# A change to a kernel

A Trainium2 kernel in Tile. Each change is traced through the code before it is run; then its result is given, and at the end why.

## The inputs

From the reference program:

~~~python
D_MODEL = 1024
BATCH = 1
SEQ = 512
DEPTH = 1
MEM_LEN = 256
CONV_W = D_MODEL
CONV_K = 3
SB_HEADS = 8
SB_HEAD_DIM = 128
SB_W = SB_HEADS * SB_HEAD_DIM
Q_BLOCK = 128
X_HEADS = 4
X_HEAD_DIM = D_MODEL // X_HEADS
D_FF = 2816
RMS_EPS = 1e-6
PROJ_SIZES = (CONV_W, CONV_W, CONV_W, SB_W, SB_W, SB_W, D_MODEL, D_MODEL)
kernel_name = 'hybrid_conv_stickbreak_macaron_layer'
_drawn_inputs = setup_inputs
def setup_inputs(seed: int = 0) -> dict:
    key = jax.random.key(seed)
    ks = jax.random.split(key, 21)
    f32 = jnp.float32
    def dense(k, shape):
        return jax.random.normal(k, shape, f32) * (shape[0] ** -0.5)
    def gain(k):
        return 1.0 + 0.01 * jax.random.normal(k, (D_MODEL,), f32)
    return {
        'x': jax.random.normal(ks[0], (BATCH, SEQ, D_MODEL), f32),
        'mem': jax.random.normal(ks[1], (BATCH, MEM_LEN, D_MODEL), f32),
        'g_ffn1': gain(ks[2]),
        'w_ffn1_gu': dense(ks[3], (D_MODEL, 2 * D_FF)),
        'w_ffn1_down': dense(ks[4], (D_FF, D_MODEL)),
        'g_mix': gain(ks[5]),
        'w_in': dense(ks[6], (D_MODEL, sum(PROJ_SIZES))),
        'b_gate': 0.01 * jax.random.normal(ks[7], (2 * D_MODEL,), f32),
        'conv_w': jax.random.normal(ks[8], (CONV_K, CONV_W), f32) * (CONV_K ** -0.5),
        'w_conv_out': dense(ks[9], (CONV_W, D_MODEL)),
        'w_attn_out': dense(ks[10], (SB_W, D_MODEL)),
        'w_o': dense(ks[11], (D_MODEL, D_MODEL)),
        'g_cross': gain(ks[12]),
        'g_mem': gain(ks[13]),
        'w_cq': dense(ks[14], (D_MODEL, D_MODEL)),
        'w_ckv': dense(ks[15], (D_MODEL, 2 * D_MODEL)),
        'w_co': dense(ks[16], (D_MODEL, D_MODEL)),
        'g_ffn2': gain(ks[17]),
        'w_ffn2_gu': dense(ks[18], (D_MODEL, 2 * D_FF)),
        'w_ffn2_down': dense(ks[19], (D_FF, D_MODEL)),
        'g_final': gain(ks[20]),
    }
def setup_inputs(seed=0):
    import zlib
    import numpy as np
    out = dict(_drawn_inputs(seed))
    spreads = {}
    factors = {'g_ffn1': 8.0,
     'g_mix': 6.147,
     'b_gate': 33.378,
     'g_cross': 64.0,
     'g_mem': 64.0,
     'g_ffn2': 64.0,
     'g_final': 34.837}
    for name, (base, spread) in spreads.items():
        noise = np.random.default_rng([zlib.crc32(name.encode()), seed]).standard_normal(out[name].shape)
        drawn = base * np.exp(spread * noise) if base else spread * noise
        out[name] = __import__('jax').numpy.asarray(drawn.astype(out[name].dtype))
    for name, factor in factors.items():
        out[name] = (out[name] * factor).astype(out[name].dtype)
    return out
~~~

## The kernel

This version passes the check below. Parts that the changes do not touch are left out, as marked.

~~~python
from contextlib import ExitStack, contextmanager
import concourse.bass as bass
import concourse.tile as tile
from concourse import mybir
from concourse._compat import with_exitstack
from concourse.masks import make_identity
F32 = mybir.dt.float32
F32R = mybir.dt.float32r
I32 = mybir.dt.int32
AF = mybir.ActivationFunctionType
ALU = mybir.AluOpType
AX = mybir.AxisListType
P = 128
S = 512
D = 1024
KC = D // P
M = 256
FF = 2816
FC = FF // P
HEADS = 8
XH = 4
EPS = 1e-6
G_FFN1, G_MIX, G_CROSS, G_MEM, G_FFN2 = (8 * i for i in range(5))
B_GC, B_GS = 40, 48
CW = 56
NCONST = 80
BLOCKS = tuple((n, min(512, FF - n)) for n in range(0, FF, 512))
def _pairs():
    out = []
    for n, w in BLOCKS:
        c, m = n // P, w // P // 2
        out += [(c + j, c + m + j) for j in range(m)]
    return out
PAIRS = _pairs()
UP = (1, 2, 5, 3, 6, 7, 4)
DOWN = (1, 5, 6, 3, 7, 2, 4)
BANK = {1: "A", 2: "B", 3: "C", 4: "A", 5: "C", 6: "A", 7: "A"}
OPENS = (1, 2, 5)
SIDE = (1, 2, 4, 7, 6, 5, 3)
WIDE = 1408
AHEAD = 2
UNITS_AHEAD, LOADS_AHEAD = 4, 5
@with_exitstack
def layer_kernel(ctx, tc, xt, xr, memt, consts, g_final, w_gu1, w_dn1, w_dt1, w_qk, w_v, w_cx, w_cb, w_gate,
                 w_mix, w_o, w_ck, w_cv, w_cq, w_co, w_gu2, w_dn2, w_dt2, out):
    nc = tc.nc
    cpool = ctx.enter_context(tc.tile_pool(name="cpool", bufs=1))
    spool = ctx.enter_context(tc.tile_pool(name="spool", bufs=4))
    psum = ctx.enter_context(tc.tile_pool(name="psum", bufs=8, space=bass.MemoryType.PSUM))
    dram = ctx.enter_context(tc.tile_pool(name="dram", bufs=1, space=bass.MemoryType.DRAM))
    kept = ctx.enter_context(tc.tile_pool(name="kept", bufs=1))
    KEPT = dict(x1=((P, 1024), 4), whi=((P, 1024), 3), wlo=((P, 1024), 3), E=((P, 4, S), 2), A=((P, S), 8),
                first=((P, 1024), 2))
    pools = {}
    def kept_tile(tag, dt=F32):
        shape, n = KEPT[tag]
        return kept.tile(list(shape), dt, tag=tag, name=nm(tag), bufs=n)
    @contextmanager
    def phase(**bufs):
        with ExitStack() as s:
            for name, n in bufs.items():
                pools[name] = s.enter_context(tc.tile_pool(name=nm(name), bufs=n, reuse_waits="tile"))
            yield
    names = {}
    def nm(base):
        names[base] = names.get(base, 0) + 1
        return f"{base}{names[base]}"
    def act_tile(dt=F32):
        return pools["a"].tile([P, S], dt, tag="a", name=nm("a"))
    def front():
        out = [(kept_tile("A", F32R), kept_tile("A", F32R)) for _ in range(4)]
        for _ in range(2):
            t = kept_tile("E", F32R)
            out += [(t[:, 0, :], t[:, 1, :]), (t[:, 2, :], t[:, 3, :])]
        return out
    def wide_tile(dt=F32):
        return pools["a"].tile([P, WIDE], dt, tag="Z", name=nm("w"), bufs=3)
    def bank(shape=(P, S)):
        return psum.tile(list(shape), F32, tag="ps", name=nm("ps"))
    def zbank():
        return psum.tile([P, S], F32, tag="ps", name=nm("z"))
    cst = cpool.tile([P, NCONST], F32, name="cst")
    def col(base, i):
        return cst[:, base + i:base + i + 1]
    ident = cpool.tile([P, P], F32, name="ident")
    ones = cpool.tile([P, P], F32, name="ones")
    nc.gpsimd.memset(ones, 1.0)
    scratch = spool.tile([P, 1], F32, tag="scratch", name="scratch", bufs=1)
    nc.scalar.activation(scratch, ones[:, :1], AF.Copy)
    warm = zbank()
    for _ in range(8):
# ... lines 92 to 94 left out
    def dma(out_, in_, queue="sync", **kw):
        engine = getattr(nc, queue)
        if queue in last:
            with tc.issue_after(last[queue].ins):
                last[queue] = engine.dma_start(out=out_, in_=in_, **kw)
        else:
            last[queue] = engine.dma_start(out=out_, in_=in_, **kw)
    def mul(out_, a, b):
        nc.vector.tensor_tensor(out=out_, in0=a, in1=b, op=ALU.mult)
    def split_hi(hi, src, scale=None):
        if scale is None:
            nc.scalar.activation(hi, src, AF.Copy)
        else:
            nc.scalar.activation(hi, src, AF.Copy, scale=scale)
    def split_lo(lo, src, hi, scale=None):
        if scale is None:
            nc.vector.tensor_tensor(out=lo, in0=src, in1=hi.bitcast(F32), op=ALU.subtract)
        else:
            nc.vector.scalar_tensor_tensor(out=lo, in0=src, scalar=scale, in1=hi.bitcast(F32),
                                           op0=ALU.mult, op1=ALU.subtract)
    def split(src, scale=None, room=None):
        hi, lo = room or (act_tile(F32R), act_tile(F32R))
        split_hi(hi, src, scale)
        split_lo(lo, src, hi, scale)
        return hi, lo
    def split_narrow(src, scale=None):
        t = act_tile(F32R)
        hi, lo = t[:, :M], t[:, M:]
        split_hi(hi, src, scale)
        split_lo(lo, src, hi, scale)
        return hi, lo
    def split_some(src, c):
        hi = act_tile(F32R)
        lo = act_tile(F32R)
        split_hi(hi[:, c], src[:, c])
        split_lo(lo[:, c], src[:, c], hi[:, c])
        return hi, lo
    def mm3(ps, wh, wl, xh, xl, first, last, **kw):
        nc.tensor.matmul(ps, wh, xh, start=first, stop=False, **kw)
        nc.tensor.matmul(ps, wh, xl, start=False, stop=False, **kw)
        nc.tensor.matmul(ps, wl, xh, start=False, stop=last, **kw)
    prog = []
    def step(fn, block=None, half=0, width=P):
        prog.append((fn, block, half, width))
    def run():
# ... lines 140 to 145 left out
        def load():
            block = blocks[len(raws)]
            raws.append([])
            for half in range(2):
                raw = kept_tile("x1")
                dma(raw, block[:, half * 1024:(half + 1) * 1024])
                raws[-1].append(raw)
        def prepare(n):
            _, block, half, width = prog[n]
            at = next(i for i, b in enumerate(blocks) if b is block)
            while len(raws) < min(at + 2, len(blocks)):
                load()
            hi, lo = kept_tile("whi", F32R), kept_tile("wlo", F32R)
            src = raws[at][half]
            split_hi(hi, src)
            split_lo(lo, src, hi)
            parts[n] = tuple(t.rearrange("p (k c) -> p k c", c=width) for t in (hi, lo))
        ready = used = 0
        for n, (fn, block, _, _) in enumerate(prog):
# ... lines 165 to 174 left out
    held = []
    def evacuate(fn):
        if held:
            held.append(fn)
        else:
            fn()
    def hold():
        held.append(None)
    def release():
        fns = held[1:]
        held.clear()
        for fn in fns:
            fn()
    def tile_step(block, half, xs, evac, n=S, k0=0, ktot=KC, box=None):
        box = {} if box is None else box
        def fn(hi, lo):
            nk = hi.shape[1]
            if k0 == 0:
                box["ps"] = bank((P, n))
            ps = box["ps"]
            for k in range(nk):
                mm3(ps, hi[:, k, :], lo[:, k, :], *xs[k0 + k], k0 + k == 0, k0 + k == ktot - 1)
            if k0 + nk == ktot:
                evacuate(lambda: evac(ps))
        step(fn, block, half)
    def rows_steps(blocks, xs, ntok, evac):
        ps = {}
        for q in range(4):
            def fn(hi, lo, q=q):
                for t in range(ntok):
                    if q == 0:
                        ps[t] = bank()
                    c = slice(t * P, (t + 1) * P)
                    for k in range(2):
                        kk = 2 * q + k
                        xh, xl = xs[kk]
                        nc.tensor.matmul(ps[t], xh[:, c], hi[:, k, :], start=kk == 0, stop=False)
                        nc.tensor.matmul(ps[t], xh[:, c], lo[:, k, :], start=False, stop=False)
                        nc.tensor.matmul(ps[t], xl[:, c], hi[:, k, :], start=False, stop=kk == KC - 1)
                    if q == 3:
                        evacuate(lambda t=t: evac(t, ps[t]))
            step(fn, blocks[q // 2], q % 2, 512)
    class Norm:
        def __init__(self, n=S, room=act_tile):
            self.n, self.acc, self.room = n, None, room
        def square(self, h):
            sq = self.room()[:, :self.n]
            nc.scalar.activation(sq, h, AF.Square)
            return sq
        def add(self, h):
            sq = self.square(h)
            if self.acc is None:
                self.acc = sq
            else:
                nc.vector.tensor_tensor(out=self.acc, in0=self.acc, in1=sq, op=ALU.add)
        def reduce(self, last=None):
            nt = self.n // P
            ps = zbank()
            parts = [self.acc] if last is None else [self.acc, last]
            for part in parts:
                for t in range(nt):
                    nc.tensor.matmul(ps[:, t:t + 1], part[:, t * P:(t + 1) * P], ones[:, 0:1],
                                     start=part is self.acc and t == 0, stop=part is parts[-1],
                                     skip_group_check=True)
            self.newton(ps[:, :nt])
        def newton(self, sums):
            nt = self.n // P
            v = spool.tile([P, nt], F32, tag="nv", name=nm("nv"))
            nc.vector.tensor_scalar(out=v, in0=sums, scalar1=1.0 / D, scalar2=EPS, op0=ALU.mult, op1=ALU.add)
            yi = spool.tile([P, nt], I32, tag="nyi", name=nm("nyi"))
            nc.vector.tensor_scalar(out=yi, in0=v.bitcast(I32), scalar1=1, scalar2=None,
                                    op0=ALU.logical_shift_right)
            y0 = spool.tile([P, nt], I32, tag="ny0", name=nm("ny0"))
            nc.vector.tensor_scalar(out=y0, in0=yi, scalar1=-1.0, scalar2=float(0x5F3759DF),
                                    op0=ALU.mult, op1=ALU.add)
            y = y0.bitcast(F32)
            for _ in range(3):
                a = spool.tile([P, nt], F32, tag="na", name=nm("na"))
                nc.vector.scalar_tensor_tensor(out=a, in0=y, scalar=-0.5, in1=y, op0=ALU.mult, op1=ALU.mult)
                b = spool.tile([P, nt], F32, tag="nb", name=nm("nb"))
                nc.vector.tensor_tensor(out=b, in0=a, in1=v, op=ALU.mult)
                y2 = spool.tile([P, nt], F32, tag="ny", name=nm("ny"), bufs=8)
                nc.vector.scalar_tensor_tensor(out=y2, in0=b, scalar=1.5, in1=y, op0=ALU.add, op1=ALU.mult)
                y = y2
            self.cols = y
        def diagonal(self):
            self.dg = act_tile(F32R), act_tile(F32R)
            for t in range(self.n // P):
                hi, lo = (d[:, t * P:(t + 1) * P] for d in self.dg)
                y = self.cols[:, t:t + 1]
                nc.vector.tensor_scalar(out=hi, in0=ident, scalar1=y, scalar2=None, op0=ALU.mult)
                nc.vector.scalar_tensor_tensor(out=lo, in0=ident, scalar=y, in1=hi.bitcast(F32),
                                               op0=ALU.mult, op1=ALU.subtract)
        def spread(self, copy=None):
            ps = zbank()[:, :self.n]
            for i, d in enumerate(self.dg):
                nc.tensor.matmul(ps, ones_r, d[:, :self.n], start=i == 0, stop=i == 1)
            self.row = act_tile()[:, :self.n]
            if copy is None:
                nc.vector.tensor_copy(out=self.row, in_=ps)
            else:
                copy(self.row, ps)
        def spread_and_release(self):
            self.diagonal()
            self.spread()
            release()
    class Unit:
        def __init__(self, fn, need=-1, ready=lambda: True):
            self.fn, self.need, self.parts, self.ready = fn, need, None, ready
    class Plan:
        def __init__(self):
            self.steps, self.units, self.loads, self.loaded = [], [], [], 0
            self.behind = ()
        def step(self, fn):
            self.steps.append((fn, None))
        def load(self, fn):
            self.loads.append(fn)
            return len(self.loads) - 1
        def unit(self, fn, need, **kw):
            self.units.append(Unit(fn, need, **kw))
            return self.units[-1]
        def start_loads(self, upto):
            while self.loaded < min(upto, len(self.loads)):
                self.loads[self.loaded]()
                self.loaded += 1
        def run(self):
            made = 0
            place = {id(u): n for n, u in enumerate(self.units)}
            for fn, last in self.steps:
                if last is not None:
                    while made < min(place[id(last)] + 1 + UNITS_AHEAD, len(self.units)):
                        x = self.units[made]
                        if not x.ready():
                            break
                        self.start_loads(x.need + 1 + (LOADS_AHEAD if x.need not in (0, 1, 2, 3) else 2))
                        x.parts = x.fn()
                        made += 1
                fn()
    class Weights:
        STARTS = {"x1": 0, "x2": 3, "x3": 2}
        def __init__(self, plan, tiles, n, chain, tags):
            self.plan, self.src, self.n, self.t, self.at, self.chain, self.tags = plan, tiles, n, {}, {}, chain, tags
            self.size = [q[0].shape[-1] for q in tiles]
        def load(self, x, u):
            def fn():
                t = weight_tile(self.tags[x] + ("b" if u >= 4 and x != "x2" else ""))[:, :self.size[u]]
                dma(t, self.src[u][self.STARTS[x]], "gpsimd" if place in self.plan.behind else "sync")
                self.t[x, u] = t
            place = self.at[x, u] = self.plan.load(fn)
        EARLY = {1: ("x1", 1), 2: ("x2", None), 5: ("x1", "x3", "x1"), 3: ("x3", 1), 6: ("x1", "x1", "x2"),
                 7: ("x3", None), 4: ("x2", None)}
        LATE = {**EARLY, 2: ("x2", "x2", "x1"), 6: ("x1", None), 4: ("x1", None)}
        DMA_ONLY = {**EARLY, 5: ("x1", 2), 6: ("x1", 3), 4: ("x1", None)}
        def unit(self, i, u):
            tiles = [x for x in self.chain[i] if isinstance(x, str)]
            return self.plan.unit(lambda: self.make(i, u), max(self.at[x, u] for x in tiles))
        def make(self, i, u):
            x, *then = self.chain[i]
            x = self.t[x, u]
            parity["n"] += 1
            hi, lo = (weight_tile(tag + ("" if parity["n"] % 5 < 3 else "b"), F32R) for tag in ("whi", "wlo"))
            m = self.size[u]
            split_hi(hi[:, :m], x)
            split_lo(lo[:, :m], x, hi[:, :m])
            if len(then) == 2:
                src, dst = (self.t[k, u] for k in then)
                nc.vector.tensor_tensor(out=dst, in0=dst, in1=src, op=ALU.add)
            elif then[0] is not None:
                dma(x, self.src[u][then[0]], "gpsimd", accum_op=ALU.add)
            return [(hi[:, j:j + self.n], lo[:, j:j + self.n]) for j in range(0, m, self.n)]
    def mm_strassen(ps, sides, units, first, last, **kw):
        parts = [x for u in units for x in u.parts]
        for k, ((ah, al), (bh, bl)) in enumerate(zip(sides, parts)):
            nc.tensor.matmul(ps, ah, bh, start=first and k == 0, stop=False, **kw)
            nc.tensor.matmul(ps, ah, bl, start=False, stop=False, **kw)
            nc.tensor.matmul(ps, al, bh, start=False, stop=last and k == len(parts) - 1, **kw)
    xbufs = dict(x1b=2, x2=3, x3=4, x3b=2, whib=2, wlob=2)
    parity = {"n": 0}
    def weight_tile(tag, dt=F32):
        if tag in KEPT:
            return kept_tile(tag, dt)
        return pools["w"].tile([P, 1024], dt, tag=tag, name=nm(tag), bufs=xbufs[tag])
    def side_tile(dt=F32R, tag="side"):
        return pools["s"].tile([P, 1024], dt, tag=tag, name=nm("s"), bufs={"side": 8, "raw": 4}[tag])
    def up(g, r, w_gu, begin, source, norm):
        plan, parts = Plan(), {}
        plan.behind = (4, 5, 6, 7)
        spilled = [dram.tile([P, 7, min(4, len(PAIRS) - a), 256], F32, name=nm("spilled"))
                   for a in range(0, len(PAIRS), 4)]
        def half(t):
            return t.rearrange("p (k c) -> p k c", c=256)
        box = {}
        def operands():
            x = [kept_tile("E") for _ in range(2)]
            box["s3"], box["s4"] = x[0][:, :, 256:], x[1][:, :, :256]
            for k in range(2):
                src = source[:, 4 * k:4 * k + 4, :] if source is not None else x[k]
                box["a11" if k == 0 else "a12"], box["a21" if k == 0 else "a22"] = src[:, :, :256], src[:, :, 256:]
            return x
        def sums():
            a11, a21, a12, a22 = (box[k] for k in ("a11", "a21", "a12", "a22"))
            t, v, w = (half(side_tile(F32, "raw")) for _ in range(3))
            for k in range(4):
                nc.scalar.activation(t[:, k], a21[:, k], AF.Copy, scale=col(g, k))
            nc.gpsimd.tensor_tensor(out=box["s3"], in0=a11, in1=a21, op=ALU.subtract)
            for out_, x, g0, y, op in ((v, a22, 4, t, ALU.subtract), (w, a11, 0, v, ALU.add),
                                       (box["s4"], a12, 4, w, ALU.subtract)):
                for k in range(4):
                    nc.vector.scalar_tensor_tensor(out=out_[:, k], in0=x[:, k], scalar=col(g, g0 + k), in1=y[:, k],
                                                   op0=ALU.mult, op1=op)
            box.update(v=v, w=w)
        def make_side(i):
            if i == 5:
                sums()
            src, gains = {1: ("a11", 0), 2: ("a12", 4), 5: ("v", None), 3: ("s4", None), 6: ("w", None),
                          7: ("s3", 0), 4: ("a22", 4)}[i]
            src = box[src]
            hi, lo = (kept_tile("first", F32R), kept_tile("first", F32R)) if i == 1 else [
                side_tile(tag="raw" if i in (7, 4) else "side") for _ in range(2)]
            parts[i] = hi, lo
            if gains is None:
                sign = -1.0 if i in (3, 6) else None
                split_hi(half(hi), src, sign)
                split_lo(half(lo), src, half(hi), sign)
            else:
                for k in range(4):
                    gain = col(g, gains + k)
                    split_hi(half(hi)[:, k], src[:, k], gain)
                    split_lo(half(lo)[:, k], src[:, k], half(hi)[:, k], gain)
            if i == 5:
                norm()
        def evac_of(n):
            a = {}
            def copy(key, ps, scale=1.0, func=AF.Copy):
                a[key] = kept_tile("A")[:, :n]
                nc.scalar.activation(a[key], ps, func, scale=scale)
            def add(key, ps, op):
                nc.vector.tensor_tensor(out=a[key], in0=a[key], in1=ps, op=op)
            def gate(t):
                nc.vector.scalar_tensor_tensor(out=a["g", t], in0=a["g", t], scalar=r.cols[:, t:t + 1],
                                               in1=a.pop(("u", t)), op0=ALU.mult, op1=ALU.mult)
            def evac(i, t, ps):
                t2 = t + 2
                if i == 1:
                    copy(("g", t), ps)
                elif i == 2:
                    add(("g", t), ps, ALU.add)
                    nc.scalar.activation(a["g", t], a["g", t], AF.Silu, scale=r.cols[:, t:t + 1])
                elif i == 5:
                    copy(("u", t2), ps, -1.0)
                elif i == 3:
                    copy(("u", t), ps, -1.0)
                elif i == 6:
                    add(("u", t), ps, ALU.subtract)
                    gate(t)
                elif i == 7:
                    add(("u", t2), ps, ALU.subtract)
                elif i == 4:
                    copy(("g", t2), ps, r.cols[:, t2:t2 + 1], AF.Silu)
                    gate(t2)
            return a, evac
        def turn(a, j, m, place):
            e = kept_tile("E").rearrange("p k (a c) -> p (k a) c", c=256)
            for c, (chunk, order) in enumerate(((j, (2, 3, 0, 1)), (j + m, (0, 1, 2, 3)))):
                ps = bank()
                for n, t in enumerate(order):
                    nc.tensor.transpose(out=ps[:, n * P:(n + 1) * P], in_=a["g", t][:, chunk * P:(chunk + 1) * P],
                                        identity=ident)
                nc.scalar.activation(e[:, 2 * c:2 * c + 2, :].rearrange("p k c -> p (k c)"), ps, AF.Copy)
            nc.vector.tensor_tensor(out=e[:, 4:7:2, :], in0=e[:, 1:4:2, :],
                                    in1=e[:, 0:1, :].to_broadcast([P, 2, 256]), op=ALU.subtract)
            nc.vector.tensor_tensor(out=e[:, 5, :], in0=e[:, 6, :], in1=e[:, 1, :], op=ALU.add)
            nc.vector.tensor_tensor(out=e[:, 7, :], in0=e[:, 5, :], in1=e[:, 2, :], op=ALU.subtract)
            if place < len(PAIRS) - 1:
                nc.gpsimd.dma_start(out=spilled[place // 4][:, :, place % 4, :], in_=e[:, 1:, :])
            else:
                box["e"] = e
        place, late, row = 0, None, 0
        for b, (_, n) in enumerate(BLOCKS):
            per = 1024 // n
            units = 4 // per
            w = Weights(plan, [[w_gu[row + q * units + u] for q in range(4)] for u in range(units)], n,
                        Weights.EARLY if b else Weights.DMA_ONLY,
                        dict(x1="x2" if b == 1 else "x1", x2="x2" if b > 1 else "x1", x3="x3"))
            row += 4 * units
            for x in w.STARTS:
                for u in range(units):
                    w.load(x, u)
            a, evac = evac_of(n)
            turns = dict(zip((1, 2) if n == 512 else (2, 3), late)) if late is not None else {}
            if b == 0:
                plan.step(lambda: begin(plan, operands()))
            banks = {}
            def product(i, us, t, banks, n, evac):
                opens, name = i in OPENS, (BANK[i], t)
                if opens:
                    banks[name] = bank((P, n))
                ps = banks[name]
                sides = [tuple(x[:, k * 256 + t * P:k * 256 + (t + 1) * P] for x in parts[i]) for k in range(4)]
                mm_strassen(ps, sides, us, opens, True, skip_group_check=not opens)
                evac(i, t, ps)
            for p, i in enumerate(UP):
                if p in turns:
                    plan.step(turns[p])
                if b == 0:
                    plan.unit(lambda i=i: make_side(i), -1)
                us = [w.unit(i, u) for u in range(units)]
                for t in range(2):
                    plan.steps.append((lambda i=i, us=us, t=t, banks=banks, n=n, evac=evac:
                                       product(i, us, t, banks, n, evac), us[-1]))
            m = n // P // 2
            late = [lambda a=a, j=j, m=m, p=place + j: turn(a, j, m, p) for j in range(m)]
            place += m
        plan.run()
        def last_pair():
            late[0]()
            return box["e"]
        return spilled, last_pair
    def down(spilled, last_pair, res, w_dn, w_dt, before, done, between={}):
        plan, n, last = Plan(), len(PAIRS), {}
        tiles = [[w_dn[q * (n // 2) + u] for q in range(4)] for u in range(n // 2)] + [[w_dt[q] for q in range(4)]]
        w = Weights(plan, tiles, 512, Weights.LATE, dict(x1="x3", x2="x2", x3="x1"))
        banks = {}
        def side(i, a, m):
            box = {}
            def load():
                few = min(m, n - 1 - a)
                box["raw"] = side_tile(F32, "raw")[:, :few * 256]
                dma(box["raw"], spilled[a // 4][:, SIDE.index(i), :few, :].rearrange("p n c -> p (n c)"))
            def make():
                sign = -1.0 if i == 6 else None
                hi, lo = (side_tile(F32R)[:, :m * 256] for _ in range(2))
                few = box["raw"].shape[-1]
                split_hi(hi[:, :few], box["raw"], sign)
                split_lo(lo[:, :few], box["raw"], hi[:, :few], sign)
                if few < m * 256:
                    src = last["pair"][:, 1 + SIDE.index(i), :]
                    split_hi(hi[:, few:], src, sign)
                    split_lo(lo[:, few:], src, hi[:, few:], sign)
                return hi, lo
            return plan.unit(make, plan.load(load), ready=lambda: a + m < n or "pair" in last)
        def evac(i, t, ps):
            t2 = t + 2
            tok, half, f = {1: (t, 0, 0.5), 2: (t, 0, 0.5), 5: (t2, 1, -0.5), 3: (t, 1, -0.5), 6: (t, 1, -0.5),
                            7: (t2, 1, -0.5), 4: (t2, 0, 0.5)}[i]
            o = res(tok, half)
            nc.vector.scalar_tensor_tensor(out=o, in0=ps.rearrange("p (m c) -> p m c", c=P), scalar=f, in1=o,
                                           op0=ALU.mult, op1=ALU.add)
            done(i, t)
        def product(i, sd, us, a, m, t):
            opens, name = i in OPENS, (BANK[i], t)
            if opens and a == 0:
                banks[name] = bank()
            ps = banks[name]
            sides = [tuple(x[:, k * 256 + t * P:k * 256 + (t + 1) * P] for x in sd.parts) for k in range(m)]
            mm_strassen(ps, sides, us, opens and a == 0, a + m == n, skip_group_check=not opens)
            if a + m == n:
                evac(i, t, ps)
        cuts = list(range(0, n, 4))
        order = [(i, a) for i in DOWN for a in cuts]
        for place, (i, a) in enumerate(order):
            if place == 1:
                plan.step(lambda: last.update(pair=last_pair()))
            if place < 4:
                plan.step(lambda place=place: before(place))
            m = min(a + 4, n) - a
            parts = range(a // 2, (a + m + 1) // 2)
            for x, first in (("x1", 1), ("x3", 5), ("x2", 2)):
                if i == first:
                    for u in parts:
                        w.load(x, u)
            sd = side(i, a, m)
            us = [w.unit(i, u) for u in parts]
            for t in range(2):
                plan.steps.append((lambda i=i, sd=sd, us=us, a=a, m=m, t=t: product(i, sd, us, a, m, t), us[-1]))
            if (i, a) in between:
                plan.step(between[i, a])
        plan.run()
    h_all = cpool.tile([P, KC, S // P, P], F32, name="h")
    h = [h_all[:, k].rearrange("p t c -> p (t c)") for k in range(KC)]
    def residual(tok, half):
        return h_all[:, 4 * half:4 * half + 4, tok, :]
    r1, rm = Norm(), Norm()
    xm, room = [None] * KC, []
    def load_x(plan, x):
        def quarter(k, s_):
            dma(x[k][:, :, s_:s_ + 256], xt[4 * k:4 * k + 4, :, s_:s_ + 256].rearrange("k p s -> p k s"))
        dma(cst, consts, "gpsimd")
        quarter(0, 0)
        plan.start_loads(2)
        quarter(1, 0)
        plan.start_loads(4)
        quarter(0, 256)
        quarter(1, 256)
    def squares_of(tok, half, sums):
        sq = side_tile(F32, "raw")[:, :S]
        nc.scalar.activation(sq.rearrange("p (k c) -> p k c", c=P), residual(tok, half), AF.Square,
                             accum_out=sums[:, 4 * half + tok:4 * half + tok + 1])
    def add_halves(sums, n=4):
        both = spool.tile([P, n], F32, tag="both", name=nm("both"))
        nc.vector.tensor_tensor(out=both, in0=sums[:, :n], in1=sums[:, 4:4 + n], op=ALU.add)
        return both
    def norm1():
        dma(h_all, xr, "gpsimd")
        sums = spool.tile([P, 8], F32, tag="sums1", name="sums0", bufs=2)
        for tok in range(4):
            for half in range(2):
                squares_of(tok, half, sums)
        r1.newton(add_halves(sums))
    turned = {}
    def turn_tokens(ms, ts):
        for m in ms:
            if m not in turned:
                turned[m] = bank()
        for t in ts:
            for m in ms:
                nc.tensor.transpose(out=turned[m][:, t * P:(t + 1) * P], in_=h_all[:, m, t, :], identity=ident)
    def split_turned(ms):
        for m in ms:
            ps = turned.pop(m)
            xm[m] = split(ps, col(G_MIX, m), room[(m + 4) % KC])
            nc.scalar.activation(h[m], ps, AF.Copy)
    with phase(s=1, w=1):
        up_done = up(G_FFN1, r1, w_gu1, load_x, None, norm1)
        sums = spool.tile([P, 8], F32, tag="sums1", name="sums1", bufs=2)
        def squares(i, t):
            part = {2: (t, 0), 3: (t, 1), 7: (t + 2, 1), 4: (t + 2, 0)}.get(i)
            if part is not None:
                squares_of(*part, sums)
        def upper():
            room.extend(front())
            for m in range(4, KC):
                turn_tokens([m], range(4))
                split_turned([m])
        down(*up_done, residual, w_dn1, w_dt1, lambda place: None, squares,
             {(2, 8): upper, (4, 4): lambda: turn_tokens(range(4), (0, 1))})
        rm.newton(add_halves(sums))
    mixer_pools = phase(a=43, c=1)
    mixer_pools.__enter__()
    fence = pools["c"].tile([P, S], F32, name="fence")
    ceil = pools["c"].tile([P, S], F32, name="ceil")
    ones_r = pools["c"].tile([P, P], F32R, name="ones_r")
    negones = pools["c"].tile([P, P], F32R, name="negones")
    negtri = pools["c"].tile([P, P], F32R, name="negtri")
    nc.vector.tensor_scalar(out=ones_r, in0=ones, scalar1=1.0, scalar2=None, op0=ALU.mult)
    def late_constants():
        nc.gpsimd.memset(fence, 1.0)
        nc.gpsimd.affine_select(out=fence[:, :P], in_=fence[:, :P], pattern=[[1, P]], compare_op=ALU.is_gt,
                                fill=0.0, base=0, channel_multiplier=-1)
        nc.gpsimd.affine_select(out=fence[:, 2 * P:], in_=fence[:, 2 * P:], pattern=[[1, 2 * P]],
                                compare_op=ALU.is_gt, fill=0.0, base=-P, channel_multiplier=-1)
        tri = act_tile()[:, :P]
        nc.gpsimd.affine_select(out=tri, in_=ones, pattern=[[-1, P]], compare_op=ALU.is_ge, fill=0.0,
                                base=0, channel_multiplier=1)
        nc.vector.tensor_scalar(out=negones, in0=ones, scalar1=-1.0, scalar2=None, op0=ALU.mult)
        nc.vector.tensor_scalar(out=negtri, in0=tri, scalar1=-1.0, scalar2=None, op0=ALU.mult)
        nc.vector.tensor_scalar(out=ceil, in0=fence, scalar1=1.0e4, scalar2=-1.0e4, op0=ALU.mult, op1=ALU.add)
    row2 = act_tile()
    qk = {}
    def ev_q(hd, ps):
        f = act_tile()
        nc.vector.scalar_tensor_tensor(out=f, in0=ps, scalar=float(P) ** -0.5, in1=rm.row,
                                       op0=ALU.mult, op1=ALU.mult)
        qk["q", hd] = split(f)
    def ev_k(hd, ps):
        f = act_tile()
        mul(f, ps, rm.row)
        qk["k", hd] = split(f)
    qk_blocks = [w_qk[hd] for hd in range(HEADS)]
    def q_step(hd):
        tile_step(qk_blocks[hd], 0, xm, lambda ps: ev_q(hd, ps))
    def k_step(hd):
        tile_step(qk_blocks[hd], 1, xm, lambda ps: ev_k(hd, ps))
    vs = {}
    def values(half):
        def ev(t, ps):
            vs[half, t] = split(ps, rm.cols[:, t:t + 1])
        rows_steps(w_v[half], xm, 4, ev)
    places = {0: (0, slice(0, S), slice(0, S)), 1: (1, slice(P, S), slice(P, S)),
              2: (2, slice(0, 256), slice(256, S)), 3: (2, slice(256, S), slice(256, S))}
    spans = {0: slice(0, S), 1: slice(P, S), 2: slice(0, S)}
    starts = {0: 0, 1: S, 2: 896}
    regions = {0: slice(0, S), 1: slice(S, 896), 2: slice(896, WIDE)}
    fenced = {0: P, 1: P, 2: S}
    zs, sps, ys, yc = {}, {}, [], []
    def scores(hd):
        qh, ql = qk.pop(("q", hd))
        kh, kl = qk.pop(("k", hd))
        z = zs[hd] = {b: zbank() for b in (2, 1, 0)}
        for j in (3, 2, 1, 0):
            b, c, cq = places[j]
            ck = slice(j * P, (j + 1) * P)
            mm3(z[b][:, c], kh[:, ck], kl[:, ck], qh[:, cq], ql[:, cq], j != 2, True, skip_group_check=j == 2)
        t = wide_tile()
        for b in (2, 1, 0):
            nc.scalar.activation(t[:, regions[b]], z[b][:, spans[b]], AF.Abs)
        nc.scalar.activation(t, t, AF.Exp, scale=-1.0)
        nc.scalar.activation(t, t, AF.Ln, bias=1.0)
        for b in (2, 1, 0):
            tb = t[:, regions[b]]
            nc.vector.scalar_tensor_tensor(out=tb, in0=z[b][:, spans[b]], scalar=0.0, in1=tb,
                                           op0=ALU.max, op1=ALU.add)
            f = fenced[b]
            mul(tb[:, :f], tb[:, :f], fence[:, :f])
        hi, lo = wide_tile(F32R), wide_tile(F32R)
        split_hi(hi, t)
        split_lo(lo, t, hi)
        later = act_tile()
        nc.vector.tensor_tensor(out=later[:, 256:], in0=t[:, 896:1152], in1=t[:, 1152:], op=ALU.add)
        after1 = split_some(later, slice(256, S))
        nc.vector.tensor_tensor(out=later[:, 256:], in0=later[:, 256:], in1=t[:, 640:896], op=ALU.add)
        nc.vector.tensor_copy(out=later[:, P:256], in_=t[:, S:640])
        after0 = split_some(later, slice(P, S))
        sps[hd] = t, (hi, lo), (after0, after1)
    av = {}
    def sticks(hd):
        z = zs.pop(hd)
        t, sp, after = sps.pop(hd)
        for b in (2, 1, 0):
            if b == 2:
                sums = [(slice(256, S), negtri, sp, slice(1152, WIDE)), (slice(0, 256), negones, sp, slice(1152, WIDE)),
                        (slice(0, 256), negtri, sp, slice(896, 1152))]
            else:
                c = slice((b + 1) * P, S)
                sums = [(c, negones, after[b], c), (spans[b], negtri, sp, regions[b])]
            for co, lhs, src, ci in sums:
                for part in range(2):
                    nc.tensor.matmul(z[b][:, co], lhs, src[part][:, ci], start=False,
                                     stop=part == 1 and lhs is negtri, skip_group_check=True)
            f = slice(spans[b].start, spans[b].start + fenced[b])
            nc.vector.tensor_tensor(out=z[b][:, f], in0=z[b][:, f], in1=ceil[:, :fenced[b]], op=ALU.min)
            nc.scalar.activation(t[:, regions[b]], z[b][:, spans[b]], AF.Exp)
        ah, al = sp
        split_hi(ah, t)
        split_lo(al, t, ah)
        av[hd] = ah, al
    def gather(hd, late):
        y = bank()
        ah, al = av.pop(hd)
        for j in range(4):
            b, c, cq = places[j]
            c = slice(starts[b] + c.start - spans[b].start, starts[b] + c.stop - spans[b].start)
            vh, vl = vs[hd // 4, j]
            vc = slice((hd % 4) * P, (hd % 4 + 1) * P)
            mm3(y[:, cq], vh[:, vc], vl[:, vc], ah[:, c], al[:, c], j == 0, j == 3)
        if late:
            f = act_tile()
            nc.scalar.activation(f, y, AF.Copy)
            ys.append(f)
        else:
            ys.append(split(y))
    cv = {}
    def ev_cc(ps):
        cv["t"] = act_tile()
        mul(cv["t"], ps, row2)
    def ev_cx(c, ps):
        p = cv["t"]
        mul(p, ps, p)
        s = act_tile()
        nc.vector.tensor_scalar(out=s, in0=p, scalar1=col(CW, 16 + c), scalar2=None, op0=ALU.mult)
        nc.vector.scalar_tensor_tensor(out=s[:, 1:], in0=p[:, :S - 1], scalar=col(CW, 8 + c), in1=s[:, 1:],
                                       op0=ALU.mult, op1=ALU.add)
        nc.vector.scalar_tensor_tensor(out=s[:, 2:], in0=p[:, :S - 2], scalar=col(CW, c), in1=s[:, 2:],
                                       op0=ALU.mult, op1=ALU.add)
        mul(s, s, rm.row)
        cv["s"] = s
    def ev_cb(late, ps):
        s = cv["s"]
        mul(s, ps, s)
        yc.append(s if late else split(s))
    gates = {}
    def ev_gate(m, j, ps, sig=True):
        t = act_tile()
        mul(t, ps, rm.row)
        gates[m, j] = t
        if sig:
            sigmoid(m, j)
    def sigmoid(m, j):
        nc.scalar.activation(gates[m, j], gates[m, j], AF.Sigmoid, bias=col((B_GC, B_GS)[j], m))
    gate_blocks = [w_gate[m] for m in range(KC)]
    def gate_step(m, j, sig=True):
        tile_step(gate_blocks[m], j, xm, lambda ps: ev_gate(m, j, ps, sig))
    LATE = 5
    step(hold)
    first = {}
    def first_part(j, ks, hi=None, lo=None):
        if hi is not None:
            first[j] = bank(), hi, lo
        ps, hi, lo = first[j]
        for k in ks:
            mm3(ps, hi[:, k, :], lo[:, k, :], *xm[k], k == 4, k == 3)
        if ks[0] == 0:
            evacuate(lambda: (ev_q, ev_k)[j](0, ps))
    step(lambda: turn_tokens(range(4), (2,)))
    step(lambda hi, lo: first_part(0, range(4, KC), hi, lo), qk_blocks[0], 0)
    def lower():
        turn_tokens(range(4), (3,))
        split_turned(range(4))
# ... lines 773 to 799 left out
    def split_late(i):
        for lst in (ys, yc):
            t = kept_tile("first", F32R) if i == 0 else None
            lst[i] = split(lst[i], room=None if t is None else (t[:, :S], t[:, S:]))
# ... lines 804 to 809 left out
    def ev_conv_out(m, ps):
        mul(gates[m, 0], gates[m, 0], ps)
    def ev_attn_out(m, ps):
        g, f = gates.pop((m, 1)), gates.pop((m, 0))
        mul(g, g, ps)
        nc.vector.tensor_tensor(out=f, in0=f, in1=g, op=ALU.add)
        mg.append(split(f))
# ... lines 817 to 821 left out
    def after_mixer(m, ps):
        nc.vector.tensor_tensor(out=h[m], in0=ps, in1=h[m], op=ALU.add)
        if not xc:
            room[:] = front()
        xc.append(split(h[m], col(G_CROSS, m), room[m]))
        rc.add(h[m])
    mx, rmem = [], Norm(M)
    def load_mem():
        for half in range(2):
            t = kept_tile("x1").rearrange("p (k c) -> p k c", c=M)
            dma(t, memt[:, half * 1024:(half + 1) * 1024].rearrange("p (k c) -> p k c", c=M))
            mx.append(t)
    def split_mem():
        raw = list(mx)
        mx.clear()
        for k in range(KC):
            t = raw[k // 4][:, k % 4, :]
            mx.append(split_narrow(t, col(G_MEM, k)))
            rmem.add(t)
# ... lines 841 to 853 left out
    def scales():
        rc.reduce()
        for name, f in (("pos", float(M) ** -0.5), ("neg", -float(M) ** -0.5)):
            scl[name] = spool.tile([P, 4], F32, tag=name, name=name, bufs=1)
            nc.vector.tensor_scalar(out=scl[name], in0=rc.cols, scalar1=f, scalar2=None, op0=ALU.mult)
    def ev_ck(ps):
        f = act_tile()[:, :M]
        mul(f, ps, rmem.row)
        kts.append(split_narrow(f))
# ... lines 863 to 871 left out
    def ev_cq(c, ps):
        cq[c] = split(ps)
    cq_blocks = [w_cq[u] for u in range(XH)]
    def cq_steps(hd):
        for j in range(2):
            tile_step(cq_blocks[hd], j, xc, lambda ps, c=2 * hd + j: ev_cq(c, ps))
    def softmax(hd):
        for two in range(2):
# ... lines 880 to 886 left out
            mxt = spool.tile([P, 2], F32, tag="mxt", name=nm("mxt"))
            nc.vector.reduce_max(out=mxt, in_=sc.rearrange("p (i m) -> p i m", m=M), axis=AX.X)
            nb = spool.tile([P, 2], F32, tag="nb1", name=nm("nb1"))
            mul(nb, mxt, scl["neg"][:, 2 * two:2 * two + 2])
            e = act_tile()
            sm = spool.tile([P, 2], F32, tag="sm", name=nm("sm"))
# ... lines 893 to 895 left out
            rec = spool.tile([P, 2], F32, tag="rec", name=nm("rec"))
# ... lines 897 to 901 left out
    def turn(hd):
        pt = [bank(), bank()]
        for t in range(4):
            for mc in range(2):
                nc.tensor.transpose(out=pt[mc][:, t * P:(t + 1) * P], in_=es[hd, t][:, mc * P:(mc + 1) * P],
                                    identity=ident)
        pts[hd] = [split(ps) for ps in pt]
    def mix(hd):
        for c in range(2):
            po = bank()
            dcol = hd * 2 + c
            vc = slice((dcol % 4) * P, (dcol % 4 + 1) * P)
            for mc in range(2):
                vh, vl = vm[dcol // 4, mc]
                mm3(po, vh[:, vc], vl[:, vc], *pts[hd][mc], mc == 0, mc == 1)
            os_[dcol] = split(po)
    def cross_values(half):
        def ev(t, ps):
            vm[half, t] = split(ps, rmem.cols[:, t:t + 1])
        rows_steps(w_cv[half], mx, 2, ev)
# ... lines 922 to 940 left out
    def after_cross(m, ps):
        nc.vector.tensor_tensor(out=h[m], in0=ps, in1=h[m], op=ALU.add)
        rf.add(h[m])
# ... lines 944 to 949 left out
    with phase(s=1, w=1):
# ... lines 951 to 953 left out
        sums2 = spool.tile([P, 8], F32, name="sums2", bufs=1)
        def turn_back(place):
            for m in (2 * place, 2 * place + 1):
                ps = bank()
                for t in range(4):
                    nc.tensor.transpose(out=ps[:, t * P:(t + 1) * P], in_=h[m][:, t * P:(t + 1) * P], identity=ident)
                nc.scalar.activation(h[m], ps, AF.Copy)
        def squares2(i, t):
            part = {2: (t, 0), 3: (t, 1), 7: (t + 2, 1), 4: (t + 2, 0)}.get(i)
            if part is not None:
                squares_of(*part, sums2)
            if i in (2, 4):
                finish(part[0])
        def finish(tok):
            ro = Norm(P)
            both = spool.tile([P, 1], F32, tag="both", name=nm("both"))
# ... lines 970 to 982 left out
def _tiles(w):
    import numpy as np
    k, n = w.shape
    return np.ascontiguousarray(
        w.reshape(k // P, P, n // 256, 2, P).transpose(2, 1, 3, 0, 4).reshape(n // 256, P, -1))
def _paired(a, b):
    import numpy as np
    k, n = a.shape
    both = np.stack([w.reshape(k // P, P, n // P, P).transpose(2, 1, 0, 3) for w in (a, b)], axis=2)
    return np.ascontiguousarray(both.reshape(n // P, P, -1))
def _quads(w, k1, k2, n1, n2, two):
    import numpy as np
    out = []
    for ks, (n, m) in ((k1, n1), (k1, n2), (k2, n2), (k2, n1)):
        q = np.stack([w[c * P:(c + 1) * P, n:n + m] for c in ks])
        out.append(q.reshape(len(ks) // two, two, P, m).transpose(0, 2, 1, 3).reshape(-1, P, two * m))
    return np.concatenate(out)
def _up(w):
    import numpy as np
    k1, k2 = range(KC // 2), range(KC // 2, KC)
    return np.concatenate([_quads(w, k1, k2, (n, m), (FF + n, m), 1024 // m) for n, m in BLOCKS])
def _down(w):
    k1, k2 = ([p[i] for p in PAIRS] for i in range(2))
    even = len(PAIRS) // 2 * 2
    return (_quads(w, k1[:even], k2[:even], (0, 512), (512, 512), 2),
            _quads(w, k1[even:], k2[even:], (0, 512), (512, 512), 1))
def _halves(w):
    import numpy as np
    n = w.shape[1] // 512
    return np.ascontiguousarray(w.reshape(2, 4, P, n, 512).transpose(3, 0, 2, 1, 4).reshape(n, 2, P, 2048))
def kernel(**inputs):
# ... lines 1014 to 1018 left out
    def chan(a):
        return a.reshape(-1, P).T
# ... lines 1021 to 1051 left out
    for name, a in arrays.items():
        a = np.ascontiguousarray(a)
        feed[f"in_{name}"] = a
        args.append(nc.dram_tensor(f"in_{name}", a.shape, mybir.dt.from_np(a.dtype), kind="ExternalInput").ap())
    args.append(nc.dram_tensor("out_t", (S // P, P, D), F32, kind="ExternalOutput").ap())
# ... lines 1057 to 1061 left out
~~~

## The check

Each version is built for the chip and then run in the instruction-level simulator with its race detector on. The run must end, and the outputs must be finite and agree with the reference within bounds. A version can fail by a data race, a semaphore race, a deadlock, NaN or inf, wrong values, a read of memory that it has not written, or a refusal by the build. The simulator fills memory that was never written with NaN and refuses most reads of bytes that still belong to an earlier tile. Tile gives a tile its slot at its first write; tiles of one tag take their slots in the order in which the code first writes them, while other ready work may be reordered; a deadlock over slots is found when the kernel is built. The race detector takes semaphore waits and drains, with what follows from them, as order. Queue order serves between TensorE's matmuls and transposes, except in the row-tile case below; on another engine it does not order a compute instruction's write after an earlier compute instruction's read, whatever the distance. It also counts as data races, when nothing orders them, two engines on one PSUM bank and 32-partition quadrant, reads included; two matmuls from different row tiles of one tiling mode into one bank and quadrant; and two Pool instructions in which different Q7 cores both read or both write the same 16 partitions, the cores being counted from each operand's start partition. A wait on an engine's compute instruction covers its earlier compute instructions. Most reads of SBUF or PSUM bytes last written under another tensor's name are refused, padding included.

## Change 1, to the kernel above

~~~diff
--- before.py
+++ after.py
@@ -373,7 +373,7 @@
             return x
         def sums():
             a11, a21, a12, a22 = (box[k] for k in ("a11", "a21", "a12", "a22"))
-            t, v, w = (half(side_tile(F32, "raw")) for _ in range(3))
+            t, v, w = (half(side_tile(F32)) for _ in range(3))
             for k in range(4):
                 nc.scalar.activation(t[:, k], a21[:, k], AF.Copy, scale=col(g, k))
             nc.gpsimd.tensor_tensor(out=box["s3"], in0=a11, in1=a21, op=ALU.subtract)
@@ -390,7 +390,7 @@
                           7: ("s3", 0), 4: ("a22", 4)}[i]
             src = box[src]
             hi, lo = (kept_tile("first", F32R), kept_tile("first", F32R)) if i == 1 else [
-                side_tile(tag="raw" if i in (7, 4) else "side") for _ in range(2)]
+                side_tile(tag="raw" if i in (2, 5) else "side") for _ in range(2)]
             parts[i] = hi, lo
             if gains is None:
                 sign = -1.0 if i in (3, 6) else None
@@ -567,7 +567,7 @@
         quarter(0, 256)
         quarter(1, 256)
     def squares_of(tok, half, sums):
-        sq = side_tile(F32, "raw")[:, :S]
+        sq = side_tile(F32)[:, :S]
         nc.scalar.activation(sq.rearrange("p (k c) -> p k c", c=P), residual(tok, half), AF.Square,
                              accum_out=sums[:, 4 * half + tok:4 * half + tok + 1])
     def add_halves(sums, n=4):
~~~

### Trace

1. Hunks in order.
   - `sums`: `t, v, w` move from tag "raw" (4 slots) to tag "side" (8 slots).
   - `make_side`: sides 2 and 5 now take "raw"; sides 3, 6, 7 and 4 take "side". Side 1 stays in "first".
   - `squares_of`: `sq` moves from "raw" to "side", for `norm1` and both `down` runs.

   Every tile of both tags is `[P, 1024]` of 4-byte elements in pool "s", and `bufs={"side": 8, "raw": 4}` is untouched. Space is therefore equal: 12 × 4096 bytes per partition.

2. Operands. `half(...)` sees the same 1024 columns. `t, v, w` stay F32, while hi and lo keep the default F32R. All are SBUF tiles at partition 0, so the ACT, DVE and Pool operands keep their legality. No PSUM operand or DMA queue moves.

3. "raw" in `up`. `UP = (1, 2, 5, 3, 6, 7, 4)`. Side 2 takes 2 slots and side 5 takes 2, making 4 of 4. Every block's products read `parts[2]` and `parts[5]`, so these slots are held until the last block. Does any printed code in `up` ask for a fifth? `sums` and the squares of `norm1` have both moved to "side", and `turn` uses banks and "E". None does.

4. "side" in `up`, counted in program order.
   - `make_side(5)` first runs `sums()`: t, v and w make 3. `t` is last read by the instructions making `v`, `v` by the ones making `w` and by side 5's split, and `w` by S4 and later by `split_hi`/`split_lo` of side 6.
   - `norm()` follows: eight `sq` tiles, each written by one ACT instruction and never read. With w held, seven slots remain once t and v die, and each square frees its own slot after its write.
   - Side 3 brings w + 2 = 3, and side 6 brings 5. Its split then frees w, leaving 4. Side 7 makes 6 and side 4 makes 8.

   The peak is exactly 8 of 8.

5. Is w truly gone before side 4's lo needs its slot? `make_side(6)` reads `box["w"]`; sides 7 and 4 read `s3` and `a22`, which lie in E tiles or the source. Side 6's splits need only w and their own slots. Thus w's release depends on nothing from side 4, and the count closes at 8.

6. Can a square delay side 3 for ever, now that they share a tag order? Squares need `dma(h_all, xr, "gpsimd")`, queued after any earlier gpsimd DMAs. Among them are loads with `place in self.plan.behind`, here indices 4 and 5. Loads 0–3 fill "x1" (4 slots), 4 and 5 take "x3" (4 slots), and 6 and 7 take "x2" (3 slots), all fresh. Accumulating DMAs wait for splits of weights already loaded. None waits on side 3, so no cycle forms.

7. Transition to `down`. Its raw loads reuse the slots of sides 2 and 5, freed after their last-block products. Its hi/lo tiles reuse the slots of 3, 6, 7 and 4. All those products precede in TensorE program order, and none needs a `down` tile.

8. "side" in `down`. There are 11 pairs, with cuts 0, 4 and 8. Each place has one side unit and two weight units, so `+ 1 + UNITS_AHEAD` makes units up to 3(p+1)+4. At step p, sides p, p+1 and p+2 exist: 6 tiles. For p = 0 the third is held back by `ready` until `last["pair"]` exists. A middle trip has 6; the end has 2 at p = 20. A square in `done(i, t)` adds one, reaching 7 of 8, and it ends with its own ACT write.

9. "raw" in `down`. `LOADS_AHEAD` can issue up to six raw loads from i = 6 on, over 4 slots. Does a queued load block what frees it? The split of the oldest raw is on ACT and DVE, not behind the sync queue, and its data is already requested. Its hi/lo slots come from step 8. Squares no longer stand between these loads, so that tag has fewer dependencies.

10. Races and stale reads. Tile tracks the reuse of each slot. Sides are written completely before use: four chunks of 256, or `m * 256` with the last pair filling `few:`. `sq` writes 512 columns and nobody reads it; `accum_out` goes to `sums`, as before.

11. Limits. Lines 951 to 953 (the second `up` call) and part of `finish` are left out; whether they take a tile of either tag is unseen, and the verdict does not lean on them.

12. Weighing. Values are unchanged, since only slots move. The riskiest new access is side 4's lo in the eighth "side" slot, closed by `6: ("w", None)` as the last reader of w before sides 7 and 4. The forecast is a pass, with residual risk in slot deadlock.

Verdict before the run: it passes the check (chance of passing: 88 in 100).

### Result

The version passed the check. It also gave the right result on a Trainium2 chip.

## Why change 1 passed

A near version deadlocked:

~~~text
DeadlockException: Deadlock detected!
Tile s9_181 (needed by I-182, InstActivation from kernel.py::571) is waiting for a slot of tag 'raw' of pool 's1' (bufs=4); all of that tag's slots are held by s2_135, s3_136, s7_175, s8_176.
Tile x24_535 (needed by I-536, InstDMACopy from kernel.py::99) is waiting for a slot of tag 'x2' of pool 'w1' (bufs=3); all of that tag's slots are held by x21_297, x22_299, x23_499.
Tile whib9_653 (needed by I-655, InstActivation from kernel.py::106) is waiting for a slot of tag 'whib' of pool 'w1' (bufs=2); all of that tag's slots are held by whib7_501, whib8_537.
[cut]
~~~

From that version to this one:

~~~diff
--- before.py
+++ after.py
@@ -568,5 +568,5 @@
         quarter(1, 256)
     def squares_of(tok, half, sums):
-        sq = side_tile(F32, "raw")[:, :S]
+        sq = side_tile(F32)[:, :S]
         nc.scalar.activation(sq.rearrange("p (k c) -> p k c", c=P), residual(tok, half), AF.Square,
                              accum_out=sums[:, 4 * half + tok:4 * half + tok + 1])
~~~

The change gives sides 2 and 5 all four "raw" slots: `side_tile(tag="raw" if i in (2, 5) else "side")`. Products of every block read `parts[2]` and `parts[5]`, so these slots stay taken until the last block. Any other "raw" tile first written in `up` after side 5 must wait for that.

`norm()` runs right after side 5 is made and asks for eight squares. In the near version `squares_of` still took "raw". The message shows this: `s9_181` waits for a "raw" slot held by `s2_135`, `s3_136`, `s7_175`, `s8_176`. Counting names, s2/s3 are side 2, s4 to s6 are `t, v, w`, s7/s8 are side 5, and s9 is the first square. The squares feed `r.newton`, and `evac` needs `r.cols` from i == 2 on, so the last block's products likely cannot be reached; the message does not print that chain.

Here `sq = side_tile(F32)[:, :S]` takes "side". At that point at most `t, v, w` hold it, out of 8, and no one reads `sq`. Later w dies at side 6's split, so sides 3, 6, 7 and 4 fill exactly 8. The message shows a tag's slots shared and held by earlier tiles, and the check's text says that a tile takes its slot at its first write; that it keeps the slot until its last access is how Tile works, and neither text prints it.

The trace in hindsight. The forecast was right. Step 3 decided it: sides 2 and 5 fill "raw" 4 of 4 and no printed code in `up` asks for a fifth, the squares having moved. Step 4's recount holds: w plus squares, then 2 + 2 + 2 + 2 = 8 after w is gone. Step 8's counts hold too: 11 pairs, units made up to 3(p+1)+4, six side tiles, seven with a square. The pass settles the slot doubts of steps 6 and 9, and step 11's left-out second `up` call. The near run confirms step 3's premise that those four slots are held when the first square asks for one.

To carry over. When tiles that live across all blocks of a loop are moved to a small slot tag, list every later request on that tag before their last use, short scratch tiles included. A scratch tile whose result that last use depends on needs a slot that is free or frees earlier; here it got one by going to another tag.
